# A change to a kernel

A Trainium2 kernel in raw Bass for eight cores. Each change is traced through the code before it is run; then its result is given, and at the end why.

## The inputs

From the reference program:

~~~python
D_MODEL = 1024
BATCH = 1
SEQ = 1024
DEPTH = 1
HEAD_DIM = 64
NSA_HEADS = 8
NSA_KV = 2
SWA_HEADS = 8
SWA_KV = 2
SWA_WINDOW = 128
NSA_CMP_LEN = 32
NSA_CMP_STRIDE = 16
NSA_CMP_HIDDEN = 4 * HEAD_DIM
NSA_SEL_LEN = 64
NSA_TOP_N = 16
NSA_WINDOW = 512
BLOCK_Q = 128
SEL_Q_BLOCK = 64
D_FF = 4 * D_MODEL
LN_EPS = 1e-5
NEG_INF = -1e30
FORCE_SCORE = 1e9
NSA_Q = NSA_HEADS * HEAD_DIM
NSA_KVW = NSA_KV * HEAD_DIM
SWA_Q = SWA_HEADS * HEAD_DIM
SWA_KVW = SWA_KV * HEAD_DIM
IN_SIZES = (NSA_Q, NSA_KVW, NSA_KVW, NSA_KVW, NSA_KVW, NSA_KVW, NSA_KVW, 3 * NSA_HEADS, SWA_Q, SWA_KVW, SWA_KVW, D_MODEL, D_MODEL)
IN_COLS = sum(IN_SIZES)
kernel_name = "nsa_swa_sink_hybrid_deepnorm"
_drawn_inputs = setup_inputs
def setup_inputs(seed: int = 0) -> dict:
    key = jax.random.key(seed)
    ks = jax.random.split(key, 18)
    beta = (8.0 * DEPTH) ** -0.25
    def nrm(k, shape, scale):
        return jax.random.normal(k, shape, jnp.float32) * scale
    return {
        "x": nrm(ks[0], (BATCH, SEQ, D_MODEL), 1.0),
        "w_in": nrm(ks[1], (DEPTH, D_MODEL, IN_COLS), D_MODEL ** -0.5),
        "cmp_pos_k": nrm(ks[2], (DEPTH, NSA_CMP_LEN, HEAD_DIM), 0.02),
        "cmp_w1_k": nrm(ks[3], (DEPTH, NSA_CMP_LEN, HEAD_DIM, NSA_CMP_HIDDEN), (NSA_CMP_LEN * HEAD_DIM) ** -0.5),
        "cmp_w2_k": nrm(ks[4], (DEPTH, NSA_CMP_HIDDEN, HEAD_DIM), NSA_CMP_HIDDEN ** -0.5),
        "cmp_pos_v": nrm(ks[5], (DEPTH, NSA_CMP_LEN, HEAD_DIM), 0.02),
        "cmp_w1_v": nrm(ks[6], (DEPTH, NSA_CMP_LEN, HEAD_DIM, NSA_CMP_HIDDEN), (NSA_CMP_LEN * HEAD_DIM) ** -0.5),
        "cmp_w2_v": nrm(ks[7], (DEPTH, NSA_CMP_HIDDEN, HEAD_DIM), NSA_CMP_HIDDEN ** -0.5),
        "sink_logits": nrm(ks[8], (DEPTH, SWA_HEADS), 0.5),
        "w_branch_a": nrm(ks[9], (DEPTH, NSA_Q, D_MODEL), beta * NSA_Q ** -0.5),
        "w_branch_b": nrm(ks[10], (DEPTH, SWA_Q, D_MODEL), beta * SWA_Q ** -0.5),
        "w_out": nrm(ks[11], (DEPTH, D_MODEL, D_MODEL), beta * D_MODEL ** -0.5),
        "ln1_g": 1.0 + nrm(ks[12], (DEPTH, D_MODEL), 0.02),
        "ln1_b": nrm(ks[13], (DEPTH, D_MODEL), 0.02),
        "w_up": nrm(ks[14], (DEPTH, D_MODEL, D_FF), D_MODEL ** -0.5),
        "w_down": nrm(ks[15], (DEPTH, D_FF, D_MODEL), beta * D_FF ** -0.5),
        "ln2_g": 1.0 + nrm(ks[16], (DEPTH, D_MODEL), 0.02),
        "ln2_b": nrm(ks[17], (DEPTH, D_MODEL), 0.02),
    }
def setup_inputs(seed=0):
    import zlib
    import numpy as np
    out = dict(_drawn_inputs(seed))
    spreads = {}
    factors = {'cmp_pos_k': 8.0,
     'cmp_w1_k': 8.0,
     'cmp_w2_k': 7.933,
     'cmp_pos_v': 8.0,
     'cmp_w1_v': 3.642,
     'sink_logits': 8.0,
     'ln1_g': 2.774,
     'ln2_g': 8.172,
     'ln2_b': 8.219,
     'ln1_b': 6.667}
    for name, (base, spread) in spreads.items():
        noise = np.random.default_rng([zlib.crc32(name.encode()), seed]).standard_normal(out[name].shape)
        drawn = base * np.exp(spread * noise) if base else spread * noise
        out[name] = __import__('jax').numpy.asarray(drawn.astype(out[name].dtype))
    for name, factor in factors.items():
        out[name] = (out[name] * factor).astype(out[name].dtype)
    return out
~~~

## The kernel

This version passes the check below. Parts that the changes do not touch are left out, as marked.

~~~python
from contextlib import ExitStack
import numpy as np
import concourse.bass as bass
from concourse import mybir
F32 = mybir.dt.float32
F32R = mybir.dt.float32r
ALU = mybir.AluOpType
ACT = mybir.ActivationFunctionType
CORES = 8
P = 128
SEQ = 1024
D_MODEL = 1024
HEAD_DIM = 64
HEADS = 8
KV = 2
R = HEADS // KV
CMP_LEN = 32
CMP_STRIDE = 16
CMP_HIDDEN = 4 * HEAD_DIM
SWA_WINDOW = 128
NSA_WINDOW = 512
D_FF = 4 * D_MODEL
LN_EPS = 1e-5
MASKED = 2.0 ** 100
ALPHA = 2.0 ** 0.25
BRANCHES = 3
HALF = 512
KT = D_MODEL // P
KB = SEQ // P
OWN = SEQ - P
CB = SEQ // CMP_STRIDE
CT = CMP_LEN * HEAD_DIM // P
WIN_KEYS = NSA_WINDOW + P
SWA_KEYS = SWA_WINDOW + P
WIN0 = SEQ - WIN_KEYS
SWA0 = SEQ - SWA_KEYS
FC = D_FF // HALF
HT = HALF // P
QUARTER = HALF // 2
QT = QUARTER // P
SUM_PARTS = [slice(0, HALF), slice(HALF, HALF + QUARTER), slice(HALF + QUARTER, D_MODEL)]
QUARTERS = [slice(q, q + QUARTER) for q in range(0, D_MODEL, QUARTER)]
X_PARTS = [(0, slice(0, HALF)), (0, slice(HALF, SEQ))] + [(k, slice(0, SEQ)) for k in range(1, KT)]
KVW = KV * HEAD_DIM
COL_QA = 0
COL_KC = HEADS * HEAD_DIM
COL_VC = COL_KC + KVW
COL_KS = COL_VC + KVW
COL_VS = COL_KS + KVW
COL_KW = COL_VS + KVW
COL_VW = COL_KW + KVW
COL_GA = COL_VW + KVW
COL_QB = COL_GA + BRANCHES * HEADS
COL_KB = COL_QB + HEADS * HEAD_DIM
COL_VB = COL_KB + KVW
COL_GATE_A = COL_VB + KVW
COL_GATE_B = COL_GATE_A + D_MODEL
VALUE_COLS = 3 * KVW + BRANCHES * HEADS
SLOPES = [2.0 ** (-8.0 * (i + 1) / (2 * HEADS)) for i in range(2 * HEADS)]
GELU_IN = (2.0 / np.pi) ** 0.5
UNITS = ([(f"kv{i}", 2, 2 * P) for i in range(KT // 2)] + [("kb", KT, P)]
# ... lines 62 to 64 left out
         + [(f"branch{i}", 2, D_MODEL) for i in range(4)] + [(f"out{i}", 2, D_MODEL) for i in range(4)]
         + [("up0", KT // 2, HALF), ("up1", KT // 2, HALF)]
         + [unit for j in range(FC) for unit in
            ([(f"up{2 * j + 2}", KT // 2, HALF), (f"up{2 * j + 3}", KT // 2, HALF)] if j + 1 < FC else [])
            + [(f"down{2 * j}", 2, D_MODEL), (f"down{2 * j + 1}", 2, D_MODEL)]])
U = {name: n for n, (name, _, _) in enumerate(UNITS)}
INPUT_READ = U["ks"]
LATE = U["branch0"]
LAST = len(UNITS) - 1
QUERIES_AT = 194
WINDOW_KEYS_AT, TURNS_AT = 147, 77
RAW_RING = ([(3 + 8 * i, 0, LAST) for i in range(5)] + [(67, INPUT_READ + 6, LAST), (WINDOW_KEYS_AT, U["out0"], LAST)]
            + [(107, U["out1"], LAST), (115, U["out2"], LAST), (QUERIES_AT, U["out3"], LAST)]
            + [(TURNS_AT + 16 * i, U["up3"], LAST) for i in range(2)] + [(177, U["up3"], LAST)])
HI_RING = ([(43 + 8 * i, 0, LAST, 0) for i in range(3)] + [(169 + 8 * i, 0, U["q3"], 0) for i in range(2)]
           + [(186, LATE + 2, LAST, LATE)] + [(at, U["up0"], LAST, U["out0"]) for at in (123, 139)])
WHOLE = [n for n, (name, _, _) in enumerate(UNITS) if name in ("out0", "out1")]
SPLIT = [n for n in range(len(UNITS)) if n not in WHOLE]
def ring(places, members):
    slots, before, uses, holder, count = {}, {}, {}, {}, {}
    for n in members:
        usable = [s for s, place in enumerate(places) if place[1] <= n <= place[2]]
        slot = min(usable, key=lambda s: (holder.get(s, -1), s))
        slots[n] = slot
        before[n] = holder.get(slot)
        uses[n] = count.get(slot, 0)
        holder[slot] = n
        count[slot] = uses[n] + 1
    return slots, before, uses
def low_parts(n, half):
    return 2 * SPLIT.index(n) + half + 1
RAW_SLOT, RAW_BEFORE, RAW_USE = ring(RAW_RING, range(len(UNITS)))
HI_SLOT, HI_BEFORE, _ = ring(HI_RING, SPLIT)
# ... lines 98 to 112 left out
ATT, SEGS, BLOCKS = attention_units()
ALL_BLOCKS = [(u, i) for u in ATT for i in range(len(u["blocks"]))]
PT_RING = 4
T_BANKS = (4, 5)
OUT_BANK, GATE_BANK = 6, 7
PIECE_UNITS = [n for n, (name, _, _) in enumerate(UNITS) if name.startswith(("cmp_w1", "gate"))]
PIECES = 4 * len(PIECE_UNITS)
HIDDEN_PIECES = 4 * 4
SPLIT0 = U["cmp_w1_1"]
BESIDE = [(n, half) for n in SPLIT if SPLIT0 <= n < U["out0"] for half in range(2)]
CLOSING = {u["block0"] + len(u["blocks"]) - 1: u for u in ATT if u["closes"]}
FIRST_A = 2
STEP_END = sorted(CLOSING)
PARTS = [(u, r) for u in ATT for r in range(R)]
TURNED_BEFORE = [0, 0, 0, ATT[1]["block0"] + len(ATT[1]["blocks"])] + [u["block0"] + len(u["blocks"]) for u in ATT[2:4]]
# ... lines 128 to 151 left out
    def handover(producer, engine):
        return 0.2 if "pe" in (engine_of[producer], engine) else 0.14
    def unit_end(n, slot):
        if n is None:
            return {"piece": PIECES} if HI_RING[slot][3] else {}
        if n < U["cmp_w1_0"]:
            return {}
        if n in (U["kw"], U["ks"]):
            return {"project_kw": 1} if n == U["kw"] else {"project_ks": 2}
        return {"piece": 4 * (PIECE_UNITS.index(n) + 1)} if n in PIECE_UNITS else {"branch_b": HEADS}
    def split(n, half):
        return {"split_low": sum(part <= (n, half) for part in BESIDE)}
# ... lines 164 to 211 left out
        _, _, engine, kind, n, start = min(ready)
# ... lines 213 to 216 left out
ORDER = attention_order()
def layer(nc, x_t, x_own, key_token, query_token, weights, cmp_w2, cmp_pos, sinks, ln, out):
    ctx = ExitStack()
    base = 16512
    def sb(name, at, shape, dt=F32):
        return nc.alloc_sbuf_tensor_at(name, shape, dt, offset=base + int(at * 1024))
    def sem(name):
        return ctx.enter_context(nc.semaphore(name))
# ... lines 225 to 242 left out
    UNIT = 2 * D_MODEL
    def raw_slot(name, at, dt=F32):
        if at in (TURNS_AT, TURNS_AT + 16):
            return sb(name, at, [P, 4, 2, HALF], dt)[:, :, 0, :]
        return sb(name, at, [P, UNIT], dt)
# ... lines 248 to 259 left out
    MIXERS = ("swa", "nsa")
# ... lines 261 to 264 left out
    KEYS = {"slc": (75, 0, SEQ), "win": (146, WIN0, WIN_KEYS), "swa": (165, SWA0, SWA_KEYS)}
# ... lines 266 to 272 left out
    VALUE_KINDS = [1 + (b >= WIN0 // P) + (b >= SWA0 // P) for b in range(KB)]
    TURNED_TOKENS = P * VALUE_KINDS.count(1)
    V_SLOT = [KV * sum(VALUE_KINDS[:b]) for b in range(KB + 1)]
# ... lines 276 to 282 left out
    g_t = sb("g_t", 159, [P, 2 * CMP_HIDDEN])
    g_u = sb("g_u", 161, [P, 2 * CMP_HIDDEN])
    g_out = sb("g_out", 163, [P, 2 * CMP_HIDDEN])
    g_turned = sb("g_turned", 157, [P, 2, 2, P])
    sig = sb("sig", 157, [P, 2 * D_MODEL])
    xoh = sb("xoh", 186, [P, KT, P], F32R)
    xol = sb("xol", 190, [P, KT, P], F32R)
    q_st = {m: sb(f"q_st_{m}", QUERIES_AT + 4 * i, [P, HEADS, P], F32R) for i, m in enumerate(MIXERS)}
    q_rows = sb("q_rows", 202, [P, 2, HALF])
    t_slc = sb("t_slc", 202, [P, SEQ])
    w2 = sb("w2", 206, [P, 2, 3 * HEAD_DIM])
    ln_rows = sb("ln_rows", KEYS["slc"][0], [P, 2 * 4, 2, HALF])[:, :, 0, :]
    merged = sb("merged", 131, [P, D_MODEL])
    final = sb("final", 131, [P, D_MODEL])
    side_b = sb("side_b", 135, [P, D_MODEL])
    turned = sb("turned", 165, [P, KT, P])
    turned_hi = sb("turned_hi", 165, [P, KT, P], F32R)
    turned_lo = sb("turned_lo", 169, [P, KT, P], F32R)
    h = sb("h", 173, [P, D_MODEL])
    relu = [sb(f"relu{i}", (155, 133)[i], [P, HALF]) for i in range(2)]
    xres = sb("xres", 202, [P, D_MODEL])
    usq = [sb(f"usq{i}", 135 + 2 * i, [P, HALF]) for i in range(2)]
    u_hi = [sb(f"u_hi{i}", 157 + 4 * i, [P, HT, P], F32R) for i in range(2)]
    u_lo = [sb(f"u_lo{i}", 159 + 4 * i, [P, HT, P], F32R) for i in range(2)]
    ps = ctx.enter_context(nc.psum_tensor("ps", [P, 8, HALF], F32))
    def wide(bank):
        return ps[:, bank:bank + 2, :].rearrange("p a b -> p (a b)")
    KC_BANK, VC_BANK, KB_BANK, Q_BANK, HIDDEN_BANK = 0, 2, 4, (5, 6), 7
    QT_BANK = {"swa": 4, "nsa": 7}
    GT_BANK, CMP_BANK, KW_BANK, KS_BANK = 4, 4, 2, 5
    IDLE_BANK = 7
    VT_BANK = 0
    VALUES = [((3,), 5), ((4,), 6), ((0, 1, 2), 1), ((5,), 2), ((6,), 0), ((7,), 1)]
    TURNED_GROUP = [blocks[0] for blocks, _ in VALUES].index(0)
    Y_BANK, MT_BANK = (0, 2), 4
    HT_BANK, UP_BANK, UT_BANK = (0, 1, 4, 5), (2, 3), (4, 5)
    SUM_BANK, DOWN_BANK = (6, 7, 1), (6, 0, 1)
# ... lines 320 to 322 left out
    unit_done = sem("unit_done")
# ... lines 324 to 390 left out
    merged_turned = sem("merged_turned")
    mt_ready = sem("mt_ready")
    mt_lo_ready = sem("mt_lo_ready")
# ... lines 394 to 414 left out
    stored = sem("stored")
    def sum_part(i):
        return ps[:, SUM_BANK[i], 0:SUM_PARTS[i].stop - SUM_PARTS[i].start]
    def down_part(i):
        return ps[:, DOWN_BANK[i], 0:SUM_PARTS[i].stop - SUM_PARTS[i].start]
    def unit(buffers, slots, n):
        _, tiles, cols = UNITS[n]
        if n >= U["up0"]:
            slot = buffers[slots[n]]
            return slot if len(slot.shape) == 3 else slot[:, :].rearrange("p (a c) -> p a c", c=HALF)
        return buffers[slots[n]][:, 0:tiles * cols].rearrange("p (t c) -> p t c", t=tiles)
    def raw_of(n):
        return unit(w_raw, RAW_SLOT, n)
    def block_tokens(kind, g, parity):
        rows = wide((KC_BANK, VC_BANK)[kind])[g * HEAD_DIM:(g + 1) * HEAD_DIM, :]
        return bass.AP(tensor=rows.tensor, offset=rows.offset + parity,
                       ap=[list(rows.ap[0]), [2, CT], [CMP_STRIDE, CB - 1]])
    def hi_of(n):
        return unit(w_hi, HI_SLOT, n)
    def lo_of(n):
        return unit(w_lo, RAW_SLOT, n)
    def probs(u):
        return {"swa": p_swa[u["g"]], "slc": p_slc, "wc": p_wc}[u["kind"]]
    def slope(mixer, head):
        return float(SLOPES[head + (HEADS if mixer == "nsa" else 0)])
    def query_scale(mixer, head):
        return float(np.float32(-HEAD_DIM ** -0.5 / slope(mixer, head)))
    def score_row(number):
        return wide(number % 2 if number < KV * R else 2 * (number % 2))
    def score_of(number, what, at, keys):
        row = score_row(number)
        if what == "win":
            return row.rearrange("p (b c) -> p b c", b=2)[:, :, 0:WIN_KEYS // 2]
        if what == "cmp":
            return row[:, HALF + WIN_KEYS // 2:HALF + WIN_KEYS // 2 + CB]
        return row[:, at:at + keys]
    def like_scores(row, what):
        return row.rearrange("p (b c) -> p b c", b=2) if what == "win" else row
    def value_block(u, i):
        what, b, _ = u["blocks"][i]
        if what == "cmp":
            return v_cmp[:, u["g"], :]
        return v_all[:, V_SLOT[b] + KV * ("slc", "win", "swa").index(what) + u["g"], :]
    def keys_out(what, bank, rows):
        if what == "win":
            return ps[rows, bank:bank + 2, 0:WIN_KEYS // 2]
        return ps[rows, bank, 0:min(HALF, KEYS[what][2])]
    def keys_in(keys, what, rows, g, half):
        if what == "slc":
            return keys[what][rows, g, half, :]
        part = keys[what][rows, g, :]
        return part.rearrange("p (a b) -> p a b", a=2) if what == "win" else part
    def ln_row(i, cols):
        return ln_rows[:, 2 * i + cols.start // HALF, cols.start % HALF:cols.start % HALF + cols.stop - cols.start]
    def halves_of(n):
        tiles = UNITS[n][1] if n < U["up0"] else 4
        return slice(0, tiles // 2), slice(tiles // 2, tiles)
    def value_slots(group):
        blocks, bank = VALUES[group]
        first, end = V_SLOT[blocks[0]], V_SLOT[blocks[-1] + 1]
        return slice(first, end), ps[:, bank, 0:(end - first) * HEAD_DIM].rearrange("p (n d) -> p n d", d=HEAD_DIM)
    cmp_values = ps[0:CB, CMP_BANK, P:3 * P].rearrange("p (g d) -> p g d", g=KV)[:, :, HEAD_DIM:P]
    STEPS = len(STEP_END)
# ... lines 478 to 496 left out
        for part, (k, cols) in enumerate(X_PARTS):
# ... lines 498 to 556 left out
        def scale(u, r):
            pool.wait_ge(scale_ready, u["part0"] + r + 1)
            for i, (what, _, keys, at) in enumerate(u["row"]):
                row = probs(u)[:, r, at:at + keys]
                c = u["seg0"] + r * len(u["row"]) + i
                column = BRANCHES * (R * u["g"] + r) + {"cmp": 0, "slc": 1, "win": 2, "swa": 0}[what]
                pool.tensor_scalar(row, row, row_s[:, c:c + 1],
                                   1.0 if what == "swa" else gate[:, column:column + 1],
                                   ALU.mult, ALU.mult).then_inc(probs_ready, 1)
        for _, n in ORDER["pool"]:
            scale(*PARTS[n])
    @block.scalar
    def _(act):
        def split(n):
            for half in range(2):
                split_half(n, half)
        def split_half(n, half):
            act.wait_ge(w_loaded[RAW_SLOT[n]], 16 * (RAW_USE[n] + 1))
            done_before = HI_RING[HI_SLOT[n]][3]
            if HI_BEFORE[n] is not None:
                act.wait_ge(unit_done, HI_BEFORE[n] + 1)
            elif done_before:
                act.wait_ge(unit_done, done_before)
            tiles = halves_of(n)[half]
            act.activation(hi_of(n)[:, tiles], unit(w_raw, RAW_SLOT, n)[:, tiles], ACT.Copy).then_inc(w_hi_ready, 1)
        def keys_high(what, bank, copies=range(2 * KV), half=0):
            for copy in copies:
                g, to = divmod(copy, 2)
                rows = slice(g * HEAD_DIM, (g + 1) * HEAD_DIM)
                act.activation(keys_in(k_hi, what, slice(to * HEAD_DIM, (to + 1) * HEAD_DIM), g, half),
                               keys_out(what, bank, rows), ACT.Copy).then_inc(k_hi_ready[what], 1)
        def queries_high(m):
            act.wait_ge(q_turned, MIXERS.index(m) + 1)
            for head in range(HEADS):
                rows = slice((head % 2) * HEAD_DIM, (head % 2 + 1) * HEAD_DIM)
                act.activation(q_st[m][rows, head, :], ps[rows, QT_BANK[m], (head // 2) * P:(head // 2 + 1) * P],
                               ACT.Copy, scale=query_scale(m, head)).then_inc(q_hi_ready, 1)
        def values_high(group):
            if group < len(VALUES) - 1:
                act.wait_ge(v_done, group + 1)
            else:
                act.wait_ge(unit_done, U["v1"] + 1)
            slots, found = value_slots(group)
            act.activation(v_all[:, slots, 0:HEAD_DIM], found, ACT.Copy).then_inc(v_hi_ready, 1)
        def blocks_high(kind):
            act.wait_ge(cx_ready, 2 * KV * (kind + 1))
            act.activation(cx_hi[kind][:, :, :], cx_raw[kind][:, :, :], ACT.Copy).then_inc(cx_hi_ready, 1)
        for part, (k, cols) in enumerate(X_PARTS):
            if part == 0 or (k % 2 == 0 and k > 0):
                split(U["kv0"] + k // 2)
            act.wait_ge(x_loaded[part], 16)
            act.activation(xh[:, k, cols], x_raw[:, k, cols], ACT.Copy).then_inc(xh_ready, 1)
        for name in ("kb", "q0", "q1", "q2", "q3"):
            split(U[name])
# ... lines 611 to 613 left out
        act.wait_ge(unit_done, U["q1"] + 1)
        act.activation(q_rows[:, 0, :], ps[:, Q_BANK[0], :], ACT.Copy).then_inc(q_copied[0], 1)
        split(U["v1"])
        act.wait_ge(unit_done, U["q3"] + 1)
        act.activation(q_rows[:, 1, :], ps[:, Q_BANK[1], :], ACT.Copy).then_inc(q_copied[1], 1)
        blocks_high(0)
        split(U["cmp_w1_0"])
        act.wait_ge(vt_done, 1)
        act.activation(vt_rows[:, :], ps[:, VT_BANK, 0:TURNED_TOKENS], ACT.Copy).then_inc(vt_copied, 1)
        queries_high("swa")
        for group in range(len(VALUES)):
# ... lines 625 to 632 left out
        def hidden_out():
            act.wait_ge(unit_done, U["cmp_w1_3"] + 1)
            act.activation(g_in[:, :], ps[:, HIDDEN_BANK, :], ACT.Copy).then_inc(hidden_copied, 1)
        def gelu_tanh():
            act.wait_ge(gelu_step, 3)
            act.activation(g_u[:, :], g_t[:, :], ACT.Tanh, scale=float(GELU_IN)).then_inc(tanh_done, 1)
        def gelu_turned():
            act.wait_ge(g_turn_done, 1)
            act.activation(g_turned[:, :, :, :], ps[:, GT_BANK, :].rearrange("p (a b c) -> p a b c", a=2, b=2),
                           ACT.Copy).then_inc(g_turned_ready, 1)
        def compressed_high():
            act.wait_ge(cmp_done, 1)
            act.activation(k_hi["cmp"][:, :, :], ps[:, CMP_BANK, 0:KV * CB].rearrange("p (g c) -> p g c", g=KV),
                           ACT.Copy).then_inc(cmp_hi_ready, 1)
            act.activation(v_cmp[:, :, 0:HEAD_DIM], cmp_values, ACT.Copy).then_inc(cmp_hi_ready, 1)
        def exponentials(u, r):
            for s, (what, _, keys, at) in enumerate(u["row"]):
                c = u["seg0"] + r * len(u["row"]) + s
                act.wait_ge(row_max, c + 1)
                if what == "swa":
                    act.wait_ge(sinks_placed, u["g"] + 1)
                row = probs(u)[:, r, at:at + keys + (what == "swa")]
                act.activation(row, row, ACT.Exp, scale=-1.0, bias=m_neg[:, c:c + 1],
                               accum_out=row_l[:, c:c + 1]).then_inc(exp_done, 1)
        def turned_high(t, u, i):
            rows = CB if u["blocks"][i][0] == "cmp" else P
            act.wait_ge(probs_turned, t + 1)
            if t >= PT_RING:
                act.wait_ge(values_done, t - PT_RING + 1)
            act.activation(pt_hi[t % PT_RING][0:rows, :, :],
                           ps[0:rows, T_BANKS[t % 2], :].rearrange("p (r q) -> p r q", r=R),
                           ACT.Copy).then_inc(pt_hi_ready, 1)
        def output_part(step):
            act.wait_ge(values_done, STEP_END[step] + 1)
            if step:
                act.wait_ge(o_ready, 2 * step)
            act.activation(o_part[:, :, :], ps[HEAD_DIM:P, OUT_BANK, :].rearrange("p (r q) -> p r q", r=R),
                           ACT.Copy).then_inc(o_part_ready, 1)
        def output_high(step):
            u = CLOSING[STEP_END[step]]
            tiles = slice(2 * u["g"], 2 * u["g"] + 2)
            act.wait_ge(o_ready, 2 * (step + 1))
            act.activation(o_hi[u["mixer"]][:, tiles, :], o_raw[u["mixer"]][:, tiles, :], ACT.Copy).then_inc(o_hi_ready, 1)
        def gate_out(c):
            act.wait_ge(unit_done, U["gate0"] + 2 * c + 2)
            if c == 0:
                act.wait_ge(cmp_done, 1)
            act.activation(sig[:, c * HALF:(c + 1) * HALF], ps[:, GATE_BANK, :], ACT.Copy).then_inc(gate_copied, 1)
        for kind, n in ORDER["act"]:
            if kind == "exp":
# ... lines 683 to 705 left out
                act.wait_ge(gate_copied, 2 * n + 2)
                cols = slice(n * D_MODEL, (n + 1) * D_MODEL)
                act.activation(sig[:, cols], sig[:, cols], ACT.Sigmoid).then_inc(sig_ready, 1)
            elif kind == "hidden_out":
                hidden_out()
            elif kind == "gelu_tanh":
                gelu_tanh()
            elif kind == "gelu_turned":
                gelu_turned()
            elif kind == "cmp_high":
                compressed_high()
            else:
                split_half(*BESIDE[n])
        act.wait_ge(exp_warm, 1)
        act.activation(warm[:, :], eps[:, :], ACT.Sqrt).then_inc(sqrt_warm, 1)
        split(U["out2"])
        for half, to in enumerate((turned, turned_hi)):
            act.wait_ge(merged_turned, half + 1)
            act.activation(to[:, half * HT:(half + 1) * HT, :],
                           ps[:, MT_BANK + half, :].rearrange("p (t q) -> p t q", t=HT), ACT.Copy).then_inc(mt_ready, 1)
            if half == 0:
                split(U["out3"])
        for name in ("up0", "up1", "up2"):
            split(U[name])
        def deviation(n):
            act.wait_ge(var_ready, n + 1)
            act.activation(rstd[:, n, 0:1], mean_var[:, n, 1:2], ACT.Sqrt, bias=eps[:, :]).then_inc(std_ready, 1)
        deviation(0)
        for q in range(len(QUARTERS)):
            act.wait_ge(h_turned, q + 1)
            act.activation(turned_hi[:, q * QT:(q + 1) * QT, :],
                           ps[:, HT_BANK[q], 0:QUARTER].rearrange("p (t q) -> p t q", t=QT), ACT.Copy).then_inc(ht_hi_ready, 1)
        def relu_out(j):
            act.wait_ge(unit_done, U[f"up{2 * j + 1}"] + 1)
            if j >= 2:
                act.wait_ge(usq_ready, j - 1)
            act.activation(relu[j % 2][:, :], ps[:, UP_BANK[j % 2], :], ACT.Relu).then_inc(relu_ready, 1)
        def square(j):
            act.wait_ge(relu_ready, j + 1)
            if j >= 2:
                act.wait_ge(u_turned, j - 1)
            act.activation(usq[j % 2][:, :], relu[j % 2][:, :], ACT.Square).then_inc(usq_ready, 1)
        def hidden_high(j):
            act.wait_ge(u_turned, j + 1)
            if j >= 2:
                act.wait_ge(unit_done, U[f"down{2 * j - 3}"] + 1)
            act.activation(u_hi[j % 2][:, :, :], ps[:, UT_BANK[j % 2], :].rearrange("p (t q) -> p t q", t=HT),
                           ACT.Copy).then_inc(u_hi_ready, 1)
        for name in ("up3", "down0"):
            split(U[name])
# ... lines 756 to 772 left out
    def _(dve):
        def split(n):
            for half in range(2):
                split_half(n, half)
        def split_half(n, half):
            dve.wait_ge(w_hi_ready, low_parts(n, half))
            tiles = halves_of(n)[half]
            dve.tensor_tensor(lo_of(n)[:, tiles], unit(w_raw, RAW_SLOT, n)[:, tiles], hi_of(n)[:, tiles],
                              ALU.subtract).then_inc(w_lo_ready, 1)
        def keys_low(what, bank, copies=range(2 * KV), half=0):
            dve.wait_ge(k_hi_ready[what], 2 * KV * (half + 1))
            for copy in copies:
                g, to = divmod(copy, 2)
                rows = slice(g * HEAD_DIM, (g + 1) * HEAD_DIM)
                dve.tensor_tensor(keys_in(k_lo, what, slice(to * HEAD_DIM, (to + 1) * HEAD_DIM), g, half),
                                  keys_out(what, bank, rows), keys_in(k_hi, what, rows, g, half),
                                  ALU.subtract).then_inc(k_lo_ready[what], 1)
        def queries_low(m):
            dve.wait_ge(q_hi_ready, HEADS * (MIXERS.index(m) + 1))
            for head in range(HEADS):
                rows = slice((head % 2) * HEAD_DIM, (head % 2 + 1) * HEAD_DIM)
                other = slice((1 - head % 2) * HEAD_DIM, (2 - head % 2) * HEAD_DIM)
                dve.scalar_tensor_tensor(out=q_st[m][other, head, :],
                                         in0=ps[rows, QT_BANK[m], (head // 2) * P:(head // 2 + 1) * P],
                                         scalar=query_scale(m, head), in1=q_st[m][rows, head, :],
                                         op0=ALU.mult, op1=ALU.subtract).then_inc(q_lo_ready, 1)
        def values_low(group):
            dve.wait_ge(v_hi_ready, group + 1)
            slots, found = value_slots(group)
            dve.tensor_tensor(v_all[:, slots, HEAD_DIM:2 * HEAD_DIM], found, v_all[:, slots, 0:HEAD_DIM],
                              ALU.subtract).then_inc(v_lo_ready, 1)
        def blocks(kind):
            dve.wait_ge(pos_in, 16)
            dve.wait_ge(edge_ready, kind + 1)
            for g in range(KV):
                for parity in range(2):
                    rows = slice(parity * HEAD_DIM, (parity + 1) * HEAD_DIM)
                    dve.tensor_tensor(cx_raw[kind][rows, :, g * CB:(g + 1) * CB - 1], block_tokens(kind, g, parity),
                                      pos_t[rows, kind, :].unsqueeze(2).to_broadcast([HEAD_DIM, CT, CB - 1]),
                                      ALU.add).then_inc(cx_ready, 1)
        def blocks_low(kind):
            dve.wait_ge(cx_hi_ready, kind + 1)
            dve.tensor_tensor(cx_lo[kind][:, :, :], cx_raw[kind][:, :, :], cx_hi[kind][:, :, :],
                              ALU.subtract).then_inc(cx_lo_ready, 1)
        dve.memset(idle[:, :], 0.0).then_inc(idle_ready, 1)
        for part, (k, cols) in enumerate(X_PARTS):
            if part == 0 or (k % 2 == 0 and k > 0):
                split(U["kv0"] + k // 2)
            dve.wait_ge(xh_ready, part + 1)
            dve.tensor_tensor(xl[:, k, cols], x_raw[:, k, cols], xh[:, k, cols], ALU.subtract).then_inc(xl_ready, 1)
        split(U["kb"])
        dve.wait_ge(sinks_in, 16)
# ... lines 825 to 852 left out
        def gelu_cube():
            dve.wait_ge(hidden_copied, 1)
            dve.tensor_tensor(g_t[:, :], g_in[:, :], g_in[:, :], ALU.mult).then_inc(gelu_step, 1)
            dve.wait_ge(gelu_step, 1)
            dve.tensor_scalar(g_t[:, :], g_t[:, :], 0.044715, 1.0, ALU.mult, ALU.add).then_inc(gelu_step, 1)
            dve.wait_ge(gelu_step, 2)
            dve.tensor_tensor(g_t[:, :], g_t[:, :], g_in[:, :], ALU.mult).then_inc(gelu_step, 1)
        def gelu_end():
            dve.wait_ge(tanh_done, 1)
            dve.tensor_scalar(g_u[:, :], g_u[:, :], 1.0, 0.5, ALU.add, ALU.mult).then_inc(gelu_step, 1)
            dve.wait_ge(gelu_step, 4)
            dve.tensor_tensor(g_out[:, :], g_u[:, :], g_in[:, :], ALU.mult).then_inc(gelu_ready, 1)
        def compressed_low():
            dve.wait_ge(cmp_hi_ready, 2)
            dve.tensor_tensor(k_lo["cmp"][:, :, :], ps[:, CMP_BANK, 0:KV * CB].rearrange("p (g c) -> p g c", g=KV),
                              k_hi["cmp"][:, :, :], ALU.subtract).then_inc(cmp_lo_ready, 1)
            dve.tensor_tensor(v_cmp[:, :, HEAD_DIM:2 * HEAD_DIM], cmp_values, v_cmp[:, :, 0:HEAD_DIM],
                              ALU.subtract).then_inc(cmp_lo_ready, 1)
        TABLE = {"swa": (t_swa, t_swa_ready), "slc": (t_slc, t_slc_ready), "win": (t_win, t_win_ready),
                 "cmp": (t_cmp, t_cmp_ready)}
# ... lines 873 to 893 left out
        def one_over_sums(u, r):
            n = len(u["row"])
            c = u["seg0"] + r * n
            dve.wait_ge(exp_done, c + n)
            dve.reciprocal(row_s[:, c:c + n], row_l[:, c:c + n]).then_inc(scale_ready, 1)
        def turned_low(t, u, i):
            rows = CB if u["blocks"][i][0] == "cmp" else P
            dve.wait_ge(pt_hi_ready, t + 1)
            dve.tensor_tensor(pt_lo[t % PT_RING][0:rows, :, :],
                              ps[0:rows, T_BANKS[t % 2], :].rearrange("p (r q) -> p r q", r=R),
                              pt_hi[t % PT_RING][0:rows, :, :], ALU.subtract).then_inc(pt_lo_ready, 1)
        def outputs(step):
            u = CLOSING[STEP_END[step]]
            dve.wait_ge(o_part_ready, u["step"] + 1)
            high = ps[0:HEAD_DIM, OUT_BANK, :].rearrange("p (a b q) -> p b a q", b=2, q=P)
            low = o_part[:, :, :].rearrange("p (a b) q -> p b a q", b=2)
            for odd in range(2):
                dve.tensor_tensor(o_raw[u["mixer"]][odd * HEAD_DIM:(odd + 1) * HEAD_DIM, 2 * u["g"]:2 * u["g"] + 2, :],
                                  high[:, odd], low[:, odd], ALU.add).then_inc(o_ready, 1)
        def output_low(step):
            u = CLOSING[STEP_END[step]]
            m, tiles = u["mixer"], slice(2 * u["g"], 2 * u["g"] + 2)
            dve.wait_ge(o_hi_ready, step + 1)
            dve.tensor_tensor(o_lo[m][:, tiles, :], o_raw[m][:, tiles, :], o_hi[m][:, tiles, :],
                              ALU.subtract).then_inc(o_lo_ready, 1)
        for kind, n in ORDER["dve"]:
            if kind == "maxima":
# ... lines 921 to 942 left out
        def branch_done(side, half):
            if half == 0:
                dve.wait_ge(y_half_done, side + 1)
            else:
                dve.wait_ge(unit_done, U["branch0"] + 2 * side + 2)
        dve.wait_ge(sig_ready, 1)
        for half, cols in enumerate(halves):
            branch_done(0, half)
            dve.tensor_tensor(side_b[:, cols], sig[:, cols], ps[:, Y_BANK[0] + half, :], ALU.mult).then_inc(gated, 1)
        def merge(half):
            dve.wait_ge(sig_ready, 2)
            branch_done(1, half)
            cols = halves[half]
            dve.tensor_tensor(merged[:, cols], sig[:, D_MODEL + half * HALF:D_MODEL + (half + 1) * HALF],
                              ps[:, Y_BANK[1] + half, :], ALU.mult).then_inc(gated, 1)
            dve.wait_ge(gated, 2 + half + 1)
            dve.tensor_tensor(merged[:, cols], merged[:, cols], side_b[:, cols], ALU.add).then_inc(merged_ready, 1)
        merge(0)
        split(U["out2"])
        merge(1)
        split(U["out3"])
        dve.wait_ge(mt_ready, 2)
        dve.tensor_tensor(turned_lo[:, HT:KT, :], ps[:, MT_BANK + 1, :].rearrange("p (t q) -> p t q", t=HT),
                          turned_hi[:, HT:KT, :], ALU.subtract).then_inc(mt_lo_ready, 1)
        for name in ("up0", "up1"):
            split(U[name])
        def moments(n, rest, done_units, dst):
            for i, cols in enumerate(SUM_PARTS):
                if i < len(SUM_PARTS) - 1:
                    dve.wait_ge(sum_part_done, (len(SUM_PARTS) - 1) * n + i + 1)
                else:
                    dve.wait_ge(unit_done, done_units)
                if n == 1 and i > 0:
                    dve.wait_ge(chunks_added, 1)
                    dve.tensor_tensor(dst[:, cols], dst[:, cols], down_part(i), ALU.add).then_inc(z_ready, 1)
                else:
                    dve.scalar_tensor_tensor(out=dst[:, cols], in0=rest[:, cols], scalar=ALPHA, in1=sum_part(i),
                                             op0=ALU.mult, op1=ALU.add).then_inc(z_ready, 1)
                dve.wait_ge(z_ready, len(SUM_PARTS) * n + i + 1)
                for q, quarter in enumerate(QUARTERS):
                    if cols.start <= quarter.start < cols.stop:
                        dve.bn_stats(stats[:, n, q, :], dst[:, quarter]).then_inc(stats_ready, 1)
            dve.wait_ge(stats_ready, len(QUARTERS) * (n + 1))
            dve.bn_aggr(mean_var[:, n, :], stats[:, n, :, :].rearrange("p a b -> p (a b)")).then_inc(var_ready, 1)
            dve.wait_ge(var_ready, n + 1)
            dve.wait_ge(ln_in[n], 32)
        def centre(n, dst, cols):
            dve.scalar_tensor_tensor(out=dst[:, cols], in0=dst[:, cols], scalar=mean_var[:, n, 0:1],
                                     in1=ln_row(2 * n, cols), op0=ALU.subtract, op1=ALU.mult).then_inc(centred, 1)
        def one_over_deviation(n):
            dve.wait_ge(std_ready, n + 1)
            dve.reciprocal(rstd[:, n, 1:2], rstd[:, n, 0:1]).then_inc(rstd_ready, 1)
        def shift(n, dst, cols, count):
            dve.wait_ge(rstd_ready, n + 1)
            dve.wait_ge(centred, count)
            dve.scalar_tensor_tensor(out=dst[:, cols], in0=dst[:, cols], scalar=rstd[:, n, 1:2],
                                     in1=ln_row(2 * n + 1, cols), op0=ALU.mult, op1=ALU.add).then_inc(shifted, 1)
        def normed_low(q):
            dve.wait_ge(ht_hi_ready, q + 1)
            dve.tensor_tensor(turned_lo[:, q * QT:(q + 1) * QT, :],
                              ps[:, HT_BANK[q], 0:QUARTER].rearrange("p (t q) -> p t q", t=QT),
                              turned_hi[:, q * QT:(q + 1) * QT, :], ALU.subtract).then_inc(ht_lo_ready, 1)
        dve.wait_ge(xres_in, 16)
        moments(0, xres, U["out3"] + 1, h)
        for q, cols in enumerate(QUARTERS):
# ... lines 1008 to 1016 left out
        def hidden_low(j):
            dve.wait_ge(u_hi_ready, j + 1)
            dve.tensor_tensor(u_lo[j % 2][:, :, :], ps[:, UT_BANK[j % 2], :].rearrange("p (t q) -> p t q", t=HT),
                              u_hi[j % 2][:, :, :], ALU.subtract).then_inc(u_lo_ready, 1)
        for j in range(FC):
            if j + 1 < FC:
# ... lines 1023 to 1040 left out
    def _(pe):
        def product(outs, stat_hi, stat_lo, moving_hi, moving_lo, first, last):
            for n, (stat, moving) in enumerate(((stat_hi, moving_hi), (stat_hi, moving_lo), (stat_lo, moving_hi))):
                for to, columns in zip(outs, range(len(outs))):
                    done = pe.matmul(to, stat, moving[columns], start=first and n == 0, stop=last and n == 2)
            return done
        def weights_ready(n, t):
            half, rest = divmod(t, UNITS[n][1] // 2)
            if rest == 0:
                pe.wait_ge(w_lo_ready, low_parts(n, half))
        def whole_ready(n):
            pe.wait_ge(w_loaded[RAW_SLOT[n]], 16 * (RAW_USE[n] + 1))
        def project_keys(n, outs, token0, width):
            for k in range(KT):
                weights_ready(n, k)
                tokens = [slice(token0 + i * width, token0 + (i + 1) * width) for i in range(len(outs))]
                done = product(outs, hi_of(n)[:, k, :], lo_of(n)[:, k, :], [xh[:, k, t] for t in tokens],
                               [xl[:, k, t] for t in tokens], k == 0, k == KT - 1)
            return done
        def stay_warm(count):
            for _ in range(count):
                pe.matmul(ps[:, IDLE_BANK, :], idle[:, 0:P], idle[:, :], start=True, stop=True)
        pe.wait_ge(idle_ready, 1)
        stay_warm(11)
        for part, (k, cols) in enumerate(X_PARTS):
# ... lines 1066 to 1095 left out
        def turn_queries(m):
            side = MIXERS.index(m)
            pe.wait_ge(q_copied[side], 1)
            for j in range(HT):
                done = pe.transpose(ps[:, QT_BANK[m], j * P:(j + 1) * P], q_rows[:, side, j * P:(j + 1) * P], ident[:, :])
            done.then_inc(q_turned, 1)
# ... lines 1102 to 1137 left out
        def project_window_keys():
            pe.wait_ge(v_lo_ready, TURNED_GROUP + 2)
            project_keys(U["kw"], [ps[:, KW_BANK + half, 0:WIN_KEYS // 2] for half in range(2)], WIN0,
                         WIN_KEYS // 2).then_inc(unit_done, 1)
        def project_selected_keys(half):
            done = project_keys(U["ks"], [ps[:, KS_BANK + half, :]], half * HALF, HALF)
            done.then_inc(unit_done if half else selected_half_done, 1)
        def turn_gelu():
            pe.wait_ge(gelu_ready, 1)
            for kind in range(2):
                for f in range(2):
                    at = (2 * kind + f) * P
                    done = pe.transpose(ps[:, GT_BANK, at:at + P], g_out[:, at:at + P], ident[:, :])
            done.then_inc(g_turn_done, 1)
        def compress():
            pe.wait_ge(w2_in, 16)
            pe.wait_ge(g_turned_ready, 1)
            for f in range(2):
                pe.matmul(ps[:, CMP_BANK, 0:KV * CB], w2[:, f, 0:2 * HEAD_DIM], g_turned[:, 0, f, :], start=f == 0, stop=f == 1)
            for g in range(KV):
                for f in range(2):
                    done = pe.matmul(ps[0:CB, CMP_BANK, (1 + g) * P:(2 + g) * P], g_turned[:, 1, f, g * CB:(g + 1) * CB],
                                     w2[:, f, HEAD_DIM:3 * HEAD_DIM], start=f == 0, stop=f == 1)
            done.then_inc(cmp_done, 1)
# ... lines 1162 to 1220 left out
        def piece_of_unit(piece):
            n, quarter = PIECE_UNITS[piece // 4], piece % 4
            tiles = UNITS[n][1] // 4
            return n, range(quarter * tiles, (quarter + 1) * tiles)
# ... lines 1225 to 1265 left out
        for kind, n in ORDER["pe"]:
# ... lines 1267 to 1289 left out
            else:
                gate_piece(n)
        def turn_merged(half):
            pe.wait_ge(merged_ready, half + 1)
            if half == 0:
                pe.wait_ge(pt_lo_ready, BLOCKS)
            for j in range(HT):
                at = half * HALF + j * P
                done = pe.transpose(ps[:, MT_BANK + half, j * P:(j + 1) * P], merged[:, at:at + P], ident[:, :])
            done.then_inc(merged_turned, 1)
        halves = [slice(0, HALF), slice(HALF, D_MODEL)]
        for half in range(2):
            for k in range(0 if half else FIRST_A, HEADS // 2):
                if half == 1 and k == 2:
                    turn_merged(0)
                branch_product("nsa", half, k)
        pe.wait_ge(o_ready, 2 * STEPS)
        pe.wait_ge(gate_copied, 4)
        pe.wait_ge(gated, 2)
        def out_product(k, parts):
            n, t = U["out0"] + k // 2, k % 2
            whole_ready(n)
            for i in parts:
                done = pe.matmul(sum_part(i), turned[:, k, :], raw_of(n)[:, t, SUM_PARTS[i]], start=k == 0, stop=False)
            return done
        for k in range(HT):
            if k == 0:
                pe.wait_ge(mt_ready, 1)
            done = out_product(k, range(len(SUM_PARTS)))
            if k % 2 == 1:
                done.then_inc(unit_done, 1)
            if k == 1:
                turn_merged(1)
        pe.wait_ge(mt_lo_ready, 1)
        for i, cols in enumerate(SUM_PARTS):
            for k in range(HT, KT):
                n, t = U["out0"] + k // 2, k % 2
                weights_ready(n, t)
                done = product([sum_part(i)], turned_hi[:, k, :], turned_lo[:, k, :], [hi_of(n)[:, t, cols]],
                               [lo_of(n)[:, t, cols]], False, k == KT - 1)
                if i == len(SUM_PARTS) - 1 and k % 2 == 1:
                    done.then_inc(unit_done, 1)
            if i < len(SUM_PARTS) - 1:
                done.then_inc(sum_part_done, 1)
        def turn_normed(q):
            pe.wait_ge(shifted, q + 1)
            for j in range(QT):
                at = QUARTERS[q].start + j * P
                done = pe.transpose(ps[:, HT_BANK[q], j * P:(j + 1) * P], h[:, at:at + P], ident[:, :])
            done.then_inc(h_turned, 1)
        pe.wait_ge(gated, 4)
        for _ in range(2):
            pe.matmul(ps[:, UP_BANK[1], :], turned[:, 0, :], turned[:, 0:HT, :].rearrange("p t q -> p (t q)"),
                      start=True, stop=True)
        turn_normed(0)
        def first_product(n, t, k):
            quarter, i = divmod(k, QT)
            if i == 0:
                if quarter + 1 < len(QUARTERS):
                    turn_normed(quarter + 1)
                pe.wait_ge(ht_hi_ready, quarter + 1)
            for part in (hi_of, lo_of):
                done = pe.matmul(ps[:, UP_BANK[0], :], turned_hi[:, k, :], part(n)[:, t, :],
                                 start=k == 0 and part is hi_of, stop=False)
            if i == QT - 1:
                pe.wait_ge(ht_lo_ready, quarter + 1)
                for back in range(QT - 1, -1, -1):
                    done = pe.matmul(ps[:, UP_BANK[0], :], turned_lo[:, k - back, :], hi_of(n)[:, t - back, :],
                                     start=False, stop=k == KT - 1 and back == 0)
            return done
# ... lines 1360 to 1376 left out
        def turn_hidden(j):
            pe.wait_ge(usq_ready, j + 1)
            if j < 2:
                pe.wait_ge(ht_lo_ready, len(QUARTERS))
            else:
                pe.wait_ge(u_lo_ready, j - 1)
            for f in range(HT):
                done = pe.transpose(ps[:, UT_BANK[j % 2], f * P:(f + 1) * P], usq[j % 2][:, f * P:(f + 1) * P], ident[:, :])
            done.then_inc(u_turned, 1)
        def down_columns(part, n, t, cols):
            at = t * D_MODEL + cols.start
            return part(n)[:, at // HALF, at % HALF:at % HALF + cols.stop - cols.start]
        def down(j):
            stat_hi, stat_lo = u_hi[j % 2], u_lo[j % 2]
            pe.wait_ge(u_lo_ready, j + 1)
            if j == 0:
                pe.wait_ge(z_ready, len(SUM_PARTS))
            for f in range(HT):
                n, t = U[f"down{2 * j + f // 2}"], f % 2
# ... lines 1396 to 1425 left out
def weight_units(w_in, cmp_w1_k, cmp_w1_v, w_branch_a, w_branch_b, w_out, w_up, w_down):
    def tiles(w, row0, count, col0, cols):
        part = w[row0:row0 + count * P, col0:col0 + cols]
        return np.ascontiguousarray(part.reshape(count, P, cols).transpose(1, 0, 2))
# ... lines 1430 to 1436 left out
    found = []
    for name, count, cols in UNITS:
# ... lines 1439 to 1455 left out
def kernel(x, w_in, cmp_pos_k, cmp_w1_k, cmp_w2_k, cmp_pos_v, cmp_w1_v, cmp_w2_v, sink_logits,
# ... lines 1457 to 1480 left out
    aps = {name: nc.dram_tensor(name, a.shape, F32, kind="ExternalInput").ap() for name, a in in_maps[0].items()}
    out = nc.dram_tensor("out", (P, D_MODEL), F32, kind="ExternalOutput").ap()
# ... lines 1483 to 1487 left out
~~~

## The check

Each version is built for the chip and then run in the instruction-level simulator with its race detector on. The run must end, and the outputs must be finite and agree with the reference within bounds. A version can fail by a data race, a semaphore race, a deadlock, NaN or inf, wrong values, a read of memory that it has not written, or a refusal by the build. The simulator fills memory that was never written with NaN and refuses most reads of bytes that still belong to an earlier tile.

## Change 1, to the kernel above

~~~diff
--- before.py
+++ after.py
@@ -77,8 +77,8 @@
             + [(107, U["out1"], LAST), (115, U["out2"], LAST), (QUERIES_AT, U["out3"], LAST)]
             + [(TURNS_AT + 16 * i, U["up3"], LAST) for i in range(2)] + [(177, U["up3"], LAST)])
 HI_RING = ([(43 + 8 * i, 0, LAST, 0) for i in range(3)] + [(169 + 8 * i, 0, U["q3"], 0) for i in range(2)]
-           + [(186, LATE + 2, LAST, LATE)] + [(at, U["up0"], LAST, U["out0"]) for at in (123, 139)])
-WHOLE = [n for n, (name, _, _) in enumerate(UNITS) if name in ("out0", "out1")]
+           + [(186, LATE + 2, LAST, LATE)] + [(123, U["up0"], LAST, U["out0"]), (139, U["out1"], LAST, U["branch2"] + 1)])
+WHOLE = [n for n, (name, _, _) in enumerate(UNITS) if name == "out0"]
 SPLIT = [n for n in range(len(UNITS)) if n not in WHOLE]
 def ring(places, members):
     slots, before, uses, holder, count = {}, {}, {}, {}, {}
@@ -718,13 +718,17 @@
                 split_half(*BESIDE[n])
         act.wait_ge(exp_warm, 1)
         act.activation(warm[:, :], eps[:, :], ACT.Sqrt).then_inc(sqrt_warm, 1)
+        def merged_out(to, half, tiles):
+            act.wait_ge(merged_turned, half + 1)
+            found = ps[:, MT_BANK + half, :].rearrange("p (t q) -> p t q", t=HT)
+            act.activation(to[:, half * HT + tiles.start:half * HT + tiles.stop, :], found[:, tiles, :],
+                           ACT.Copy).then_inc(mt_ready, 1)
+        split(U["out1"])
+        merged_out(turned, 0, slice(0, 2))
+        merged_out(turned_hi, 0, slice(2, HT))
         split(U["out2"])
-        for half, to in enumerate((turned, turned_hi)):
-            act.wait_ge(merged_turned, half + 1)
-            act.activation(to[:, half * HT:(half + 1) * HT, :],
-                           ps[:, MT_BANK + half, :].rearrange("p (t q) -> p t q", t=HT), ACT.Copy).then_inc(mt_ready, 1)
-            if half == 0:
-                split(U["out3"])
+        merged_out(turned_hi, 1, slice(0, HT))
+        split(U["out3"])
         for name in ("up0", "up1", "up2"):
             split(U[name])
         def deviation(n):
@@ -957,13 +961,18 @@
                               ps[:, Y_BANK[1] + half, :], ALU.mult).then_inc(gated, 1)
             dve.wait_ge(gated, 2 + half + 1)
             dve.tensor_tensor(merged[:, cols], merged[:, cols], side_b[:, cols], ALU.add).then_inc(merged_ready, 1)
+        def merged_low(half, tiles, copies):
+            dve.wait_ge(mt_ready, copies)
+            to = slice(half * HT + tiles.start, half * HT + tiles.stop)
+            found = ps[:, MT_BANK + half, :].rearrange("p (t q) -> p t q", t=HT)
+            dve.tensor_tensor(turned_lo[:, to, :], found[:, tiles, :], turned_hi[:, to, :], ALU.subtract).then_inc(mt_lo_ready, 1)
         merge(0)
+        split(U["out1"])
+        merged_low(0, slice(2, HT), 2)
+        merge(1)
         split(U["out2"])
-        merge(1)
+        merged_low(1, slice(0, HT), 3)
         split(U["out3"])
-        dve.wait_ge(mt_ready, 2)
-        dve.tensor_tensor(turned_lo[:, HT:KT, :], ps[:, MT_BANK + 1, :].rearrange("p (t q) -> p t q", t=HT),
-                          turned_hi[:, HT:KT, :], ALU.subtract).then_inc(mt_lo_ready, 1)
         for name in ("up0", "up1"):
             split(U[name])
         def moments(n, rest, done_units, dst):
@@ -1312,15 +1321,20 @@
             for i in parts:
                 done = pe.matmul(sum_part(i), turned[:, k, :], raw_of(n)[:, t, SUM_PARTS[i]], start=k == 0, stop=False)
             return done
-        for k in range(HT):
-            if k == 0:
-                pe.wait_ge(mt_ready, 1)
+        pe.wait_ge(mt_ready, 1)
+        for k in range(2):
             done = out_product(k, range(len(SUM_PARTS)))
-            if k % 2 == 1:
-                done.then_inc(unit_done, 1)
-            if k == 1:
-                turn_merged(1)
+        done.then_inc(unit_done, 1)
+        turn_merged(1)
         pe.wait_ge(mt_lo_ready, 1)
+        for k in range(2, HT):
+            n, t = U["out1"], k - 2
+            weights_ready(n, t)
+            done = product([sum_part(i) for i in range(len(SUM_PARTS))], turned_hi[:, k, :], turned_lo[:, k, :],
+                           [hi_of(n)[:, t, cols] for cols in SUM_PARTS], [lo_of(n)[:, t, cols] for cols in SUM_PARTS],
+                           False, False)
+        done.then_inc(unit_done, 1)
+        pe.wait_ge(mt_lo_ready, 2)
         for i, cols in enumerate(SUM_PARTS):
             for k in range(HT, KT):
                 n, t = U["out0"] + k // 2, k % 2
~~~

### Trace

1. The hunks in order.
 - `HI_RING`: place 139 becomes usable from `U["out1"]`, with first-use gate `U["branch2"] + 1`; place 123 is unchanged. `WHOLE` keeps only out0, so out1 joins `SPLIT`.
 - Act: adds `split(U["out1"])`; the MT copies become three (bank 4 tiles 0-1, bank 4 tiles 2-3, bank 5 tiles 0-3), each adding 1 to `mt_ready`.
 - DVE: `split(U["out1"])`; `merged_low` runs twice, writing `turned_lo` tiles 2-3 and then 4-7, with `mt_lo_ready` reaching 2. `merge(1)` and the splits move.
 - PE: out0 keeps whole products; tiles 2 and 3 use three-term products from out1; `turn_merged(1)` sits between; a new wait `mt_lo_ready` 2.

2. Ring slots for the high parts. `ring` picks the usable slot with the oldest holder. After q3 only slots 0-2 serve until branch2 takes slot 5 (186), never held. branch3 takes the oldest of slots 0-2. out0 is not a member. At out1, slot 7 (139) is usable with holder -1, so it is chosen and `HI_BEFORE` is None. out2 and out3 take the slots of branch0 and branch1. up0 takes slot 6 (123), also never held, behind `U["out0"]`. up1 takes branch2's slot 5, up2 branch3's, up3 slot 7 after out1, down0 out2's, down1 out3's. Each later owner waits `unit_done` for its predecessor. Predecessors precede it in PE order, and out1 finishes before any up unit starts.

3. Counts. `low_parts(out1, 0)` is 2*index+1 and out2's values rise by 2. Act splits out1, out2, out3, up0, up1, up2 after BESIDE, which stops below `U["out0"]` and so is unchanged. DVE takes out1, out2, out3, up0, up1 in the same order. `w_hi_ready` and `w_lo_ready` therefore match index by index. For out1, `UNITS[n][1] // 2` is 1, so t=0 waits for half 0 and t=1 for half 1.

4. Is the raw slot of out1 fit for a low part? `RAW_RING` and its members are untouched: out1 takes place 107, newly usable there. `lo_of` indexes `w_lo` by raw slot. That place serves later up units, which are all split, so a low view of it is needed already. The list's definition is left out. DVE overwrites 107..115 only after `w_hi_ready` shows Act has read that half, and reads and writes it element for element. PE no longer reads raw out1.

5. Bytes of high slot 7: 2*1024*4 = 8 KiB, 139..147. `side_b` is 135..139, `merged` 131..135, the raw slot of out0 starts at 147, and `usq[1]` ends at 139. Those only touch at the edges. The window keys begin at 146. Their last readers are score matmuls, which run in the ordered list before branch2's second half. The values total 15 blocks by KV, 30 slots of 512 bytes, 15 KiB; their address is left out. At `unit_done` = branch2+1 PE has finished everything before the k=1 product of half 1, since matmuls complete in program order. What remains unread from attention is `o_hi`/`o_lo` of nsa tiles 2-3, and their address is left out. No printed line puts them in 139..147.

6. `turned_lo` tiles 2-3 occupy 170..171 KiB. The old write there came after `mt_ready` 2, hence after `merged_turned` 2. The new one follows `merged_turned` 1, when PE may still be in `branch_product("nsa", 1, 2)` and k=3. Could it hit bytes those products read? Printed occupants of 169..173 are high slot 3 (ends at q3) and `turned_lo`. The unprinted allocations might lie there, `o_hi` and `o_lo` included; the lines that would tell are left out. By then the attention matmuls are complete and `turn_merged(0)` waited `pt_lo_ready` for all blocks, so only the branch3 operands could matter.

7. `mt_ready` trips. Act copies bank 4 tiles 0-1 into `turned` (count 1), tiles 2-3 into `turned_hi` (2), and bank 5 into `turned_hi` (3). DVE `merged_low(0, 2:4)` waits 2 and `merged_low(1, 0:4)` waits 3. PE reads `turned` tiles 0-1 after 1, tiles 2-3 after `mt_lo_ready` 1 (which carries `mt_ready` 2), and tiles 4-7 after `mt_lo_ready` 2. One engine increments each semaphore, in order.

8. PSUM banks. Bank 4 now has a DVE reader. Act has finished both of its bank 4 copies at count 2, and its next PSUM read is bank 5. PE meanwhile writes 6, 7, 1 and then bank 5. PE's later writes to bank 4 (`HT_BANK[2]`) follow `mt_lo_ready` 1. Bank 5 is read by DVE after count 3, and PE passes `mt_lo_ready` 2 before any later write to it. DVE `merge(1)` reads bank 3 after branch3 is done; PE's warm matmul into bank 3 waits `gated` 4. No pair is open.

9. Does it lock? DVE `merge(0)` needs branch3's half 0, finished by PE before half 1. DVE `split(out1)` needs Act, which needs branch2 done: PE reaches that before `turn_merged(0)`. `turn_merged(0)` needs `merged_ready` 1, already given by `merge(0)`. PE then goes on through branch3 without needing DVE's newer work. Act copies twice, `merged_low(0)` runs, `merge(1)` runs, and `turn_merged(1)` follows out0. Act's `split(out2)` stands before its bank 5 copy and needs only branch0 done and the load. DVE's `split(out2)` precedes `merged_low(1)`, and Act's order agrees. out3 is split by both after that, and PE waits for it at k=6. No cycle.

10. Sums. Tile 0 starts banks 6, 7, 1; tiles 1-3 pass False; tile 7 alone ends each group. The three outputs of the new `product` pair with three column slices of out1 at t = k-2. The Trainium skill's page "PSUM — Partial Sum Buffer" says a matmul without `first_mm` adds where the bit is set, and no other group starts in those banks meanwhile; `turn_merged(1)` writes bank 5. hi*hi + hi*lo + lo*hi loses only the lo*lo term. out0 and out1 increment `unit_done` once each, in order.

11. The warm matmuls read `turned[:, 0:HT, :]`, whose tiles 2-3 are now written through `turned_hi`, the same bytes at 165. They are written and ordered by `mt_lo_ready` 1, and the result in bank 3 is only scratch. New operands: each `merged_low` subtract takes one PSUM and one SBUF input, both from partition 0, with 4-byte output to SBUF.

12. Weighing. Counts, slots, banks and order close. The riskiest accesses are the earlier writes to 139..147 and to `turned_lo` tiles 2-3 beside the branch3 products. For the first the closing line is the gate `U["branch2"] + 1`; for the second it is `merged_turned` behind `pt_lo_ready`. Both depend on the unprinted place of the nsa outputs, where a data race would be the first fault. No printed line shows one, so a pass is forecast.

Verdict before the run: it passes the check (chance of passing: 79 in 100).

### Result

The version read memory that it had not written, or went out of bounds.

~~~text
RuntimeError: Attempt to read data for sbuf tensor turned_155 (id: 112) accessed memory that's potentially conflicting with
  - turned_hi_156 (line 222, 
~~~

## Trying a fix

The message says that a read through `turned` touched bytes which conflict with `turned_hi`; it is cut after "(line 222, ". Both tensors start at 165, and a tile is 512 bytes per partition. Act now fills tiles 0-1 through `turned`, but `merged_out(turned_hi, 0, slice(2, HT))` fills tiles 2-3 through the other tensor. That line set the fault off: the two warm matmuls still stream `turned[:, 0:HT, :]`, four tiles. Step 11 treated equal bytes as enough; the simulator follows the tensor that owns them. `out_product` reads only k 0 and 1, which `turned` wrote, so no other printed read has the slip. A repair can keep the warm reads on tiles 0-1. Rewriting tiles 2-3 through `turned` would undo the three-term product. Four matmuls of 256 columns keep the streamed column count.

~~~diff
--- before.py
+++ after.py
@@ -1353,6 +1353,6 @@
             done.then_inc(h_turned, 1)
         pe.wait_ge(gated, 4)
-        for _ in range(2):
-            pe.matmul(ps[:, UP_BANK[1], :], turned[:, 0, :], turned[:, 0:HT, :].rearrange("p t q -> p (t q)"),
+        for _ in range(4):
+            pe.matmul(ps[:, UP_BANK[1], 0:2 * P], turned[:, 0, :], turned[:, 0:2, :].rearrange("p t q -> p (t q)"),
                       start=True, stop=True)
         turn_normed(0)
~~~

Every read through `turned` now stays on tiles 0-1, written through `turned` and ordered by `mt_ready` 1. The output has 256 columns to match and is scratch in bank 3, still behind `gated` 4. No count changes. Later `turned_hi` writes to those tiles follow `h_turned`, after these matmuls. The remaining risk is a second fault, in 139..147 or `turned_lo` tiles 2-3 beside the branch3 products, which the stop may have hidden; that is the smaller likelihood. Chance of passing: 84 in 100.

The patched version passed the check.

The pass confirms that the warm read of `turned[:, 0:HT, :]` was the fault and that no second one lay behind it in the simulator; the patched version was not run on a chip. The patch cures the name mismatch. It gives up no part of the change and adds no wait, but issues four warm matmuls instead of two. `merged[:, 0:HALF]` as moving operand was another possible mend, untried.

## Why change 1 failed

The rule comes from the message and the stated check: most reads are refused where the bytes were last written under another tensor's name, even if they are ordered and finite.

The kernel before the change had the same warm matmuls. There the first copy wrote all of tiles 0-3 under `turned`, and the second gave `turned_hi` only tiles 4-7.

On a chip the old read would find ordered, written fp32 bytes (`mt_lo_ready` 1), and its product is scratch in bank 3. By the code only the checker objects; not run on a chip.

The trace in hindsight. Step 11 went wrong. It found the exact place, "whose tiles 2-3 are now written through `turned_hi`, the same bytes at 165", and closed it with "the result in bank 3 is only scratch". That answers whether wrong values could spread and whether the accesses are ordered. It does not answer whether the read is allowed under that name, although the check refuses "most reads of bytes that still belong to an earlier tile".

Comparing the old loop `for half, to in enumerate((turned, turned_hi))` with the new `merged_out` calls, and then listing every reader of `turned`, shows the mismatch before any run.

Step 12 left this read out of its riskiest accesses. It also offered `merged_turned` behind `pt_lo_ready` as closing the early `turned_lo` write beside the branch3 products. Those waits do not order the k = 2 and 3 products of half 1, which follow `turn_merged(0)` on PE, as step 6 had partly admitted. The patched version leaves that write as it was and passed, so the check found no race there. Step 6 also spoke of an old write to `turned_lo` tiles 2-3 after `mt_ready` 2. There was none: that subtract wrote only `turned_lo[:, HT:KT, :]`, tiles 4-7, and the first printed write to tiles 2-3 was the later `normed_low`.

To carry over. When a change moves part of a buffer's writes to an aliased name, list every remaining read under the old name, warming and scratch reads included, and check its full slice against what that name still writes. Correct ordering and a discarded result do not satisfy a checker that tracks ownership of bytes.
